# A change to a kernel

A Trainium2 kernel in raw Bass. Each change is traced through the code before it is run; then its result is given, and at the end why.

## The inputs

From the reference program:

~~~python
D_MODEL = 1024
BATCH = 1
SEQ = 512
DEPTH = 1
HEAD_DIM = 64
MIX_WIDTH = D_MODEL
ATTN_WIDTH = MIX_WIDTH // 2
ATTN_Q_HEADS = ATTN_WIDTH // HEAD_DIM
ATTN_KV_HEADS = 2
KV_WIDTH = ATTN_KV_HEADS * HEAD_DIM
WINDOW = 128
ATTN_BLOCK = 128
RWKV_WIDTH = MIX_WIDTH // 4
RWKV_HEADS = RWKV_WIDTH // HEAD_DIM
DECAY_LORA = 64
ICLR_LORA = 64
RWKV_LN_EPS = 64e-5
GLA_VAL_WIDTH = MIX_WIDTH // 4
GLA_HEADS = 4
GLA_VAL_DIM = GLA_VAL_WIDTH // GLA_HEADS
GLA_KEY_WIDTH = GLA_VAL_WIDTH // 2
GLA_KEY_DIM = GLA_KEY_WIDTH // GLA_HEADS
GLA_GATE_LORA = 16
GLA_GATE_NORMALIZER = 16.0
GLA_CHUNK = 64
IN_SPLITS = (ATTN_WIDTH, KV_WIDTH, KV_WIDTH, ATTN_WIDTH,
             3 * RWKV_WIDTH, RWKV_WIDTH,
             GLA_KEY_WIDTH, GLA_KEY_WIDTH, GLA_VAL_WIDTH, GLA_VAL_WIDTH)
IN_WIDTH = 2 * ATTN_WIDTH + 2 * KV_WIDTH + 4 * RWKV_WIDTH + 2 * GLA_KEY_WIDTH + 2 * GLA_VAL_WIDTH
NORM_EPS = 1e-6
DEPTH_2 = 2
N_META = 16
BLOCK_Q = 128
ROPE_THETA = 10000.0
RMS_EPS = 1e-6
def setup_inputs(seed=0):
    out = dict(first_inputs(seed))
    for name, value in second_inputs(seed + 1).items():
        if name != "x":
            out[name + "_2"] = value
    return out
def setup_inputs(seed=0):
    import zlib
    import numpy as np
    out = dict(_drawn_inputs(seed))
    spreads = {}
    factors = {'attn_sinks': 4.357,
     'rwkv_mu_w': 8.0,
     'rwkv_a0': 4.001,
     'rwkv_k_k': 5.165,
     'rwkv_k_a': 2.887,
     'rwkv_ln_w': 3.394,
     'rwkv_ln_b': 4.687,
     'gla_gk_b': 3.448,
     'gla_norm_w': 3.373,
     'da_lambda_q1_2': 8.0,
     'da_subln_2': 3.265,
     'dsa_norm_2': 4.327,
     'dsa_idx_k_norm_2': 5.623,
     'ffn_norm_2': 2.877,
     'ffn_conv_b_2': 2.923}
    for name, (base, spread) in spreads.items():
        noise = np.random.default_rng([zlib.crc32(name.encode()), seed]).standard_normal(out[name].shape)
        drawn = base * np.exp(spread * noise) if base else spread * noise
        out[name] = __import__('jax').numpy.asarray(drawn.astype(out[name].dtype))
    for name, factor in factors.items():
        out[name] = (out[name] * factor).astype(out[name].dtype)
    return out
~~~

## The kernel

This version passes the check below. Parts that the changes do not touch are left out, as marked.

~~~python
import math
from contextlib import ExitStack
import numpy as np
from concourse import mybir
P = 128
D = 1024
KT = D // P
T1 = 512
META = 16
T2 = T1 + META
HALF = T2 // 2
KEEP = META - 4
TK = T2 - KEEP
HALF_K = TK // 2
# ... lines 15 to 17 left out
W_RING = 4
SPLIT = 2
BIG = 1e30
# ... lines 21 to 36 left out
N_OUT = 8
# ... lines 38 to 45 left out
S_DA = S_OUT1 + N_OUT
# ... lines 47 to 54 left out
def build(nc, ins, out_t):
# ... lines 56 to 75 left out
        def link(self, ins):
            self.did(ins)
            self.settle()
    psum = ctx.enter_context(nc.psum_tensor("banks", [P, 8, 512], F32))
# ... lines 80 to 82 left out
    ones = sb("ones", [P, P])
# ... lines 84 to 86 left out
    rs = sb("rs", [P, T2])
# ... lines 88 to 90 left out
    stat2 = sb("stat2", [P, 8])
    nlam = stat2[:, 4:5]
    eps_col = stat2[:, 7:8]
# ... lines 94 to 102 left out
    hn_raw = first.enter_context(nc.sbuf_tensor("hn_raw", [P, KT * (T2 + 1)], F32))
    hn1 = hn_raw[:, 0:KT * T2].rearrange("p (k t) -> p k t", k=KT)
    h1 = hn_raw[:, 0:KT * (T1 + 1)].rearrange("p (k t) -> p k t", k=KT)
# ... lines 106 to 263 left out
    otok = arena2[:, rope_at:rope_at + 5 * D].rearrange("p (n m) -> p n m", n=5)
# ... lines 265 to 278 left out
    KEYS = slice(META, T2)
    LATER = slice(P, T2)
    NL = T2 - P
    k_own, k_rs, k_inv = (prob_more[:, j, KEYS] for j in range(3))
# ... lines 283 to 302 left out
        return prob_flat[:, j, :]
    def dsa_prob(v, c):
        return prob_flat[:, v % 4 * 2 + c, :] if v % 4 < 2 else prob_more[:, (v % 4 - 2) * 2 + c, :]
    w_loaded = [sem(f"w_loaded{r}") for r in range(RING)]
# ... lines 307 to 313 stand in the diff
                   r_prod r_masked r_tokps r_toksb
        r_n0 r_nready r_tps r_tsb r_xps x_upd r_wps r_wsb r_wtsb r_mps r_ups r_usb r_kps r_sps r_ssb r_dps r_dsb r_yps r_ysb
                r_done x1_done
            rope_in rope_read rope_done v_ch v_tr v_tok a_sc a_max a_exp a_prob a_tr a_pt a_pv a_o
            hd_sq hd_sum hd_var hd_std hd_tr o_last_tr o_last_hi o_last hd_done res_done u_evac conv_done silu_done a_ready
            w_hi_done w_split_d w_negated sq_used x_hi o_hi o_split prod_done a_hi_done final_done y_sum
                    i_sc i_relu i_acc sel_done sel_spread q_last""".split()
    scattered = [sem(f"scattered{i}") for i in range(2)]
    S = {n: sem(n) for n in names}
    block = ctx.enter_context(nc.Block())
    def bank(b, n=T1):
        return psum[:, b, 0:n]
    def pair(g, parts=P):
        return psum[0:parts, 2 * (g % 3):2 * (g % 3) + 2, 0:HALF]
    def halves(v):
        return v.rearrange("p (a b) -> p a b", a=2)
    def kept_pair(g):
        return psum[:, 2 * (g % 3):2 * (g % 3) + 2, 0:HALF_K]
# ... lines 332 to 335 left out
    def in_bank(item):
        return bank(item % 8 if item < ALONE else 4 + (item - ALONE) % 2)
# ... lines 338 to 380 left out
    EPS = 1e-6
# ... lines 382 to 393 left out
    IDX_AT = {7: (0, 4), 8: (4, 8), 9: (8, 10), 10: (10, 12), 11: (12, 14), 12: (14, 16)}
    def idx_step(g, k):
        if g not in IDX_AT:
            return None
        first, end = IDX_AT[g]
# ... lines 399 to 433 left out
    def w_turn(n):
        return (n - S_DA) % W_RING, 16 * ((n - S_DA) // W_RING + 1)
    def split_at(n):
        r = w_turn(n)[0]
        return w_hi[:, r, :], w_lo[:, r, :]
    END = (slice(META, META + T1 // 2), slice(META + T1 // 2, T2))
    def tokens(v):
        return slice((0, KEEP, META)[max(0, v - 4)], T2)
# ... lines 442 to 447 left out
    def tensor_block2(pe):
# ... lines 449 to 453 left out
        ALL = ((0, HALF), (HALF, T2))
# ... lines 455 to 463 left out
        def norm_sum(v, parts=ALL):
# ... lines 465 to 467 left out
            last.then_inc(S["norm_sum"], 1)
        def project(s0, groups, v, free, after=None, parts=ALL, between=None, parts_of=None, pair_of=lambda g: g):
            for g in groups:
                w = slot(s0 + g)
                free(g)
                for k in range(KT):
                    if g == 0:
                        pe.wait_ge(S["hn_ready"], hn_base(v) + k + 1)
                    last = both(pair_of(g), w, (hn_hi, hn_lo), k, k, k == 0, k == KT - 1, parts_of(g) if parts_of else parts)
                    if k == KT - 1:
                        last.then_inc(S["slot_used"], 1)
# ... lines 479 to 623 left out
        def da_output():
# ... lines 625 to 632 left out
            for k in range(KT):
                pe.wait_ge(S["o_split"], k + 1)
                for g in range(2):
                    last = both(g, w[g], (o_hi, o_lo), k, k, k == 0, k == KT - 1)
                    if k == KT - 1:
                        last.then_inc(S["slot_used"], 1)
                if k + 2 < KT:
                    output_transposes(k + 2)
        def residual(s0, base, first_free, parts=ALL, first=0):
            for g in range(first, KT):
# ... lines 643 to 651 left out
                last.then_inc(S["slot_used"], 1)
        def residual_read(g, base):
            pe.wait_ge(S["res_done"], base + (7, 8, 6)[g])
        def ffn(i, v, s_up, s_down, base, up_parts=ALL, down_parts=ALL):
# ... lines 656 to 662 left out
            for g in range(KT - i):
# ... lines 664 to 667 left out
                for part in range(3):
# ... lines 669 to 673 left out
                    last.then_inc(S["slot_used"], 1)
                    n += 1
        pe.wait_ge(S["once_act"], 1)
# ... lines 677 to 696 left out
        first_two = [[w.rearrange("p (k m) -> p k m", k=KT) for w in split_at(S_DA + g)] for g in range(2)]
        def weight_rests(k, last):
            for g in range(2):
# ... lines 700 to 703 left out
                if last:
                    ins_.then_inc(S["slot_used"], 1)
        for g in range(2):
            pe.wait_ge(hi_loaded[g], 16)
        for k in range(KT):
            pe.wait_ge(S["hn_ready"], hn_base(2) + k + 1)
# ... lines 710 to 718 left out
        norm_sum(2)
        project(S_DA, range(2, N_DA), 2, da_free, da_after, between=first_da_scores)
        da_scores(2)
        v_transpose(7, 0)
        pe.wait_ge(S["once_dve"], 3)
# ... lines 724 to 729 left out
        def dsa_free(g):
# ... lines 731 to 733 left out
            if g == 7:
                pe.wait_ge(S["once_dve"], 9)
            g -= 3
            if g < G_QI:
                pe.wait_ge(S["once_dve"], 4)
            elif g < G_Q:
                pe.wait_ge(S["rope_read"], 8 + (g - G_QI) // 2 + 1)
            elif g < G_V:
                pe.wait_ge(S["rope_read"], 10 + (g - G_Q) // 2 + 1)
            else:
# ... lines 744 to 750 stand in the diff
            for k in range(KT):
                r = slice(32 * (k % 4), 32 * (k % 4) + 32)
                last = mm(psum[r, 5, 0:NL], wi_w[:, k, :], h[:, k, LATER], start=k < 4, stop=k >= 4)
            last.then_inc(S["once_pe"], 1)
        def index_weights_turned():
            pe.wait_ge(S["once_dve"], 6)
# ... lines 757 to 759 left out
        def index_key_folded():
            pe.wait_ge(S["once_dve"], 7)
            mm(psum[:, 7, 0:T1], fold[:, :], k_own, start=True, stop=True).then_inc(S["once_pe"], 1)
        def index_scores(g, k):
# ... lines 764 to 775 left out
            else:
                for b in range(2):
                    pe.wait_ge(scattered[b], 128 * 5)
                pe.wait_ge(S["once_dve"], 9)
# ... lines 780 to 807 left out
        def last_sum(a):
            pe.wait_ge(S["sq_used"], (KT - 1) * 5 - 1)
            mm(psum[:, 6 + a, 0:T1 // 2], ones[:, :], square_sum(6)[:, END[a]], start=True, stop=False)
            pe.wait_ge(S["norm_sq"], KT * 7 + a)
            mm(psum[:, 6 + a, 0:T1 // 2], ones[:, :], square(6, KT - 1)[:, END[a]], start=False, stop=True).then_inc(S["norm_sum"], 1)
        pe.wait_ge(S["res_done"], 24 + KT - 3)
        w = []
        for a in range(2):
            o = psum[:, 2 * ((KT - 1) % 3) + a, 0:T1 // 2]
            for k in range(FT):
                if a == 0 and k % 8 == 0:
                    w.append(slot(N_SLOTS - 3 + k // 8))
                mm(o, w[k // 8][0][:, k % 8, :], a_hi[:, k, END[a]], start=k == 0, stop=False)
                mm(o, w[k // 8][0][:, k % 8, :], a_lo[:, k, END[a]], start=False, stop=False)
                last = mm(o, w[k // 8][1][:, k % 8, :], a_hi[:, k, END[a]], start=False, stop=k == FT - 1)
                if a == 1 and k == 3:
                    last_sum(0)
            last.then_inc(S["slot_used"], 1)
        last_sum(1)
    def pool_block2(pool):
        g = nc.gpsimd
        def high_load(n):
            if n >= N_SLOTS:
                return
            if n >= S_DA + W_RING:
                pool.wait_ge(S["slot_used"], n - W_RING + 1)
            g.dma_start(split_at(n)[0], ins["weights"][n]).then_inc(hi_loaded[w_turn(n)[0]], 16)
        def low_sum(n):
            if n >= N_SLOTS:
                return
            pool.wait_ge(S["w_negated"], n - S_DA + 1)
            g.dma_start(split_at(n)[1], ins["weights"][n], accum_op=ALU.add).then_inc(lo_summed[w_turn(n)[0]], 16)
        def square_added(k):
            pool.wait_ge(S["norm_sq"], 2 * KT + k + 1)
# ... lines 842 to 852 left out
        pool.wait_ge(S["hn_ready"], 3 * KT)
        for n in range(S_DA, S_DA + W_RING):
            high_load(n)
        for k in range(KT):
            if k % 2 == 0:
                if k == 0:
                    low_sum(S_DA)
                if k < 6:
# ... lines 861 to 871 stand in the diff
            high_load(n + W_RING)
            if n > S_DA:
                low_sum(n + W_RING - 1)
            if n - S_DSA in SUMS_AT:
                rope_sums(SUMS_AT.index(n - S_DSA) + 10)
    def weight_high(act, n):
        if n >= N_SLOTS:
            return
        if n < S_DA:
            act.wait_ge(S["slot_used"], n - SPLIT + 1 if n >= S_SPLIT + SPLIT else S_IN1)
            act.wait_ge(*ring_loaded(n))
            nc.scalar.activation(ring_hi(n), ring_slot(n), ACT.Copy).then_inc(S["w_hi_done"], 1)
            return
        r, count = w_turn(n)
        act.wait_ge(hi_loaded[r], count)
        if n < S_DA + W_RING:
            act.wait_ge(S["slot_used"], S_DA)
        nc.scalar.activation(split_at(n)[1], split_at(n)[0].bitcast(F32), ACT.Copy, scale=-1.0).then_inc(S["w_negated"], 1)
    def act_block2(act, st):
        A = nc.scalar.activation
# ... lines 892 to 894 left out
        def ahead(n):
            weight_high(act, n + W_RING - 1)
        def norm_tile(v, k, gain):
            t = tokens(v)
            if v < 6:
                A(hn_hi[:, k, t], h[:, k, t], ACT.Identity, scale=gain(k)).then_inc(S["x_hi"], 1)
            if k >= 3:
                act.wait_ge(S["sq_used"], (KT - 1) * (v - 2) + k - 2)
            A(square(v, k)[:, t], h[:, k, t], ACT.Square).then_inc(S["norm_sq"], 1)
# ... lines 904 to 912 stand in the diff
                    ahead(s0 + parts * g + part)
                act.wait_ge(S["res_done"], base + g + 1)
                norm_tile(v, g, gain)
# ... lines 916 to 932 left out
        def da_exps(v):
# ... lines 934 to 937 left out
            for c in range(2):
                if hd is None:
                    dst, src = halves(prob(v, c)), psum[:, 2 * c:2 * c + 2, 0:HALF]
                else:
                    dst, src = prob(v, c)[:, 0:keys(n)], psum[:, 2 * (v % 2) + c, 0:keys(n)]
                A(dst, src, ACT.Exp, bias=stat[:, v % 4, c:c + 1], scale=-1.0, accum_out=esum[:, 2 * v + c:2 * v + c + 1]).then_inc(S["a_exp"], 1)
        def da_attention():
# ... lines 945 to 963 left out
            def root(batch, a, b):
                act.wait_ge(S["hd_var"], batch + 1)
                A(oroot[:, a:b], oroot[:, a:b], ACT.Sqrt).then_inc(S["hd_std"], 1)
            def high(j):
                output_high(j, 0, ACT.Identity, scale=stat2[:, 5:6])
# ... lines 969 to 976 left out
            last_high(0, ACT.Identity, scale=stat2[:, 5:6])
# ... lines 978 to 983 left out
        def dsa_exps(v):
            p, n = DSA_UNITS[v]
            for c in range(1 if p is None else 2):
                act.wait_ge(S["a_max"], DA_N + 2 * v + c + 1)
                x = dsa_prob(v, c)[:, 0:T2 if p is None else keys(n)]
                last = A(x, x, ACT.Exp, bias=stat[:, v % 4, c:c + 1], scale=-1.0, accum_out=stat[:, v % 4, 2 + c:3 + c])
            last.then_inc(S["a_exp"], 1)
        def dsa_attention():
# ... lines 992 to 1001 left out
            def high(first, end):
                for p in range(first, end):
# ... lines 1004 to 1013 left out
        def ffn(i, v, s_up):
            t = tokens(v + 1)
# ... lines 1016 to 1027 left out
            product_high(FT - 1)
        act.wait_ge(S["meta_in"], 16)
        for k in range(KT):
            act.wait_ge(S["x1_done"], k + 1)
# ... lines 1032 to 1037 stand in the diff
            return kz[:, m // 2, :]
        for i in range(8):
            if i:
                ahead(S_DA + 2 * i)
# ... lines 1042 to 1044 left out
            ahead(S_DA + 2 * i + 1)
        scatter(7, 3, to_k)
        for g in range(16, N_DA):
# ... lines 1048 to 1050 left out
            ahead(S_DA + g)
        da_attention()
        residual(3, S_DAO, 1, 0, lambda k: col("ffn_norm", k))
        act.dma_start(cosT, ins["cosT"]).then_inc(S["rope_in"], 16)
        act.dma_start(sinT, ins["sinT"]).then_inc(S["rope_in"], 16)
# ... lines 1056 to 1067 stand in the diff
                    dsa_exps(v)
            ahead(S_DSA + g)
            for u in range(*IDX_AT.get(g + 1, (0, 0))):
                act.wait_ge(S["i_sc"], u + 1)
                for c in range(2):
                    if u >= 2:
                        act.wait_ge(S["i_acc"], 2 * (u - 2) + c + 1)
                    A(idx_relu(u, c), idx_bank(u, c), ACT.Relu, scale=0.125).then_inc(S["i_relu"], 1)
# ... lines 1076 to 1078 left out
                    act.dma_start(sel[16 * j:16 * j + 16, 3, :], sel[0:16, 3, :]).then_inc(S["sel_spread"], 16)
            if g > G_V:
                to_tokens(g - G_V - 1)
        to_tokens(7)
# ... lines 1083 to 1101 stand in the diff
        nc.vector.tensor_tensor(ring_lo(n), ring_slot(n), ring_hi(n).bitcast(F32), ALU.subtract).then_inc(S["w_split_d"], 1)
    def vector_block2(ve, st):
        V = nc.vector
        def norm_tile(v, k, gain):
            t = tokens(v)
            if v < 6:
                ve.wait_ge(S["x_hi"], KT * v + k + 1)
                V.scalar_tensor_tensor(out=hn_lo[:, k, t], in0=h[:, k, t], scalar=gain(k), in1=hn_hi[:, k, t].bitcast(F32),
                                       op0=ALU.mult, op1=ALU.subtract).then_inc(S["hn_ready"], 1)
            if k and v > 2:
                ve.wait_ge(S["norm_sq"], KT * v + k + 1)
                if k > 1:
                    ve.wait_ge(S["sq_used"], (KT - 1) * (v - 2) + k - 1)
# ... lines 1115 to 1123 stand in the diff
        def tables_times(f):
            st.did(V.tensor_scalar(cosT, cosT, f, None, ALU.mult))
            st.link(V.tensor_scalar(sinT, sinT, f, None, ALU.mult))
        rs2 = halves(rs[:, :])
        cos2, sin2 = halves(cosT), halves(sinT)
        def rope(i, s0, g):
            ve.wait_ge(S["slot_used"], s0 + g + 2)
# ... lines 1131 to 1150 left out
        def da_values():
# ... lines 1152 to 1155 left out
            for j in range(8):
# ... lines 1157 to 1161 left out
                ve.wait_ge(S["slot_used"], S_DA + 16 + j + 1)
# ... lines 1163 to 1178 left out
        def da_last_queries():
# ... lines 1180 to 1184 left out
            last.then_inc(S["once_dve"], 1)
        def da_soft(v):
            hd, n = DA_UNITS[v]
            ve.wait_ge(S["a_sc"], v + 1)
            if hd is None:
                V.tensor_reduce(stat[:, v % 4, 0:2], psum[:, 0:4, 0:HALF].rearrange("p (c a) t -> p c a t", c=2), AX.XY, ALU.min).then_inc(S["a_max"], 1)
# ... lines 1191 to 1201 left out
        def da_attention():
# ... lines 1203 to 1225 left out
            def scale(hd):
# ... lines 1227 to 1264 left out
        def dsa_soft(v):
# ... lines 1266 to 1269 left out
            if p is None:
                V.tensor_tensor_reduce(out=halves(dsa_prob(v, 0)), in0=psum[:, 2 * (v % 2):2 * (v % 2) + 2, 0:HALF], in1=halves(sel[:, 3, :]),
                                       scale=-0.125, scalar=BIG, op0=ALU.add, op1=ALU.min, accum_out=stat[:, v % 4, 0:1]).then_inc(S["a_max"], 2)
            else:
                bias = sel[:, n - 1, 0:keys(n)] if n else causalf[:, :]
# ... lines 1275 to 1316 left out
        def residual(v, s0, parts, base, gain=None, groups=KT):
            for g in range(groups):
                ve.wait_ge(S["slot_used"], s0 + parts * (g + 1))
                x = h[:, g, tokens(v)]
# ... lines 1321 to 1327 left out
        def ffn(i, v, s_up, s_down, base, gain=None):
# ... lines 1329 to 1331 left out
            t = tokens(v + 1)
# ... lines 1333 to 1336 left out
            for g in range(N_UP):
                n = N_UP * i + g
                ve.wait_ge(S["slot_used"], s_up + g + 1)
                if i == 0:
                    V.tensor_tensor(halves(u_in[:, g % 4, 2:T2 + 2]), pair(g), rs2, ALU.mult).then_inc(S["u_evac"], 1)
                else:
                    V.tensor_tensor(halves(u_in[:, g % 4, KEEP + 2:T2 + 2]), kept_pair(g), halves(rs[:, KEEP:T2]), ALU.mult).then_inc(S["u_evac"], 1)
# ... lines 1344 to 1352 left out
                    ve.wait_ge(S["conv_done"], n + 1)
                    V.tensor_tensor(c, u_c[:, (g - 1) % 4, t], c, ALU.mult).then_inc(S["prod_done"], 1)
                elif g:
# ... lines 1356 to 1364 stand in the diff
                st.did(V.scalar_tensor_tensor(out=y1(g), in0=y1(g), scalar=small[:, 16 + g:17 + g], in1=rs[:, 0:T1], op0=ALU.mult, op1=ALU.mult))
            if 0 < g <= KT:
                ve.wait_ge(S["dve_step"], scaled + g)
# ... lines 1368 to 1370 left out
        ve.wait_ge(S["once_act"], 1)
        st.link(V.tensor_tensor(stat2[:, 4:5], stat2[:, 3:4], stat2[:, 2:3], ALU.subtract))
        st.did(V.tensor_scalar(stat2[:, 4:5], stat2[:, 4:5], -LAMBDA_INIT, None, ALU.add))
        st.link(V.tensor_scalar(stat2[:, 5:6], col("subln"), 1.0 - LAMBDA_INIT, None, ALU.mult))
        norm_scale(2)
        ve.wait_ge(S["rope_in"], 48)
        st.did(V.scalar_tensor_tensor(out=cosT, in0=cosT, scalar=-0.125, in1=rs[:, :], op0=ALU.mult, op1=ALU.mult))
        st.link(V.scalar_tensor_tensor(out=sinT, in0=sinT, scalar=-0.125, in1=rs[:, :], op0=ALU.mult, op1=ALU.mult))
        for i in range(8):
            if i == 4:
                tables_times(-8.0)
            rope(i, S_DA, 2 * i)
            if i == 0:
                V.tensor_tensor(wi_w, wi_w, col("dsa_norm", 0, 8).rearrange("p (k o) -> p k o", o=1).to_broadcast([P, KT, 32]), ALU.mult).then_inc(S["once_dve"], 1)
# ... lines 1385 to 1391 left out
        ve.wait_ge(S["rope_in"], 80)
        ve.wait_ge(S["slot_used"], S_DSA + 1)
        V.tensor_scalar(k_own, bank(0), col("idx_norm"), col("half_sign"), ALU.mult, ALU.mult).then_inc(S["once_dve"], 1)
# ... lines 1395 to 1404 stand in the diff
        V.tensor_tensor(wch[:, LATER], psum[:, 5, 0:NL], rs[:, LATER], ALU.mult).then_inc(S["once_dve"], 1)
        ve.wait_ge(S["once_dve"], 4)
        V.tensor_tensor(k_own, k_own, k_rs, ALU.mult).then_inc(S["once_dve"], 1)
# ... lines 1408 to 1410 left out
        V.tensor_copy(ki2[:, KEYS], bank(7)).then_inc(S["once_dve"], 1)
        for n, w in TILES[1:]:
            last = V.tensor_scalar(wtok[0:w, n - 1, :], psum[0:w, 3, 8 * (n - 1):8 * n], 8.0 ** -0.5, None, ALU.mult)
        last.then_inc(S["once_dve"], 1)
        ve.wait_ge(S["once_dve"], 9)
# ... lines 1416 to 1463 left out
        for j in range(8):
            ve.wait_ge(S["slot_used"], S_DSA + G_V + j + 1)
# ... lines 1466 to 1474 left out
        residual(5, S_DSAO, 1, 16, lambda k: col("ffn_norm", 8 + k))
        ffn(1, 5, S_UP1, S_DOWN1, 24)
        last = KT - 1
# ... lines 1478 to 1488 stand in the diff
                    V.tensor_tensor(h[:, k, END[a]], h[:, k, END[a]], rs[:, END[a]], ALU.mult).then_inc(S["final_done"], 1)
                else:
# ... lines 1491 to 1500 stand in the diff
        sp.dma_start(c_col, ins["c_col"]).then_inc(S["c_in"], 16)
        for k, half in ((0, "x_in"), (4, "x_in_2")):
            sp.dma_start(h[:, k:k + 4, META:T2], ins["xT"][:, k:k + 4, :]).then_inc(S[half], 16)
        for r in range(RING):
            if r == 4:
                sp.dma_start(cols[:, :], ins["columns"]).then_inc(S["params_in"], 16)
            sp.dma_start(ring[:, r, :], ins["weights"][r]).then_inc(w_loaded[r], 16)
        def refill(n):
            if n < S_IN1 + RING1:
                sp.wait_ge(S["slot_used"], n - RING + 1)
            elif n < S_SPLIT + RING1:
                sp.wait_ge(S["slot_used"], n - RING1 + 1)
            else:
                sp.wait_ge(*split_of(n - RING1))
            sp.dma_start(ring_slot(n), ins["weights"][n]).then_inc(ring_loaded(n)[0], 16)
        for n in range(RING, S_IN1):
            refill(n)
        sp.dma_start(lora1, ins["lora1"]).then_inc(S["lora_in"], 16)
        for n in range(S_IN1, S_IN1 + 6):
            refill(n)
        sp.dma_start(lora2, ins["lora2"]).then_inc(S["c_in"], 16)
        sp.dma_start(cond, ins["cond"]).then_inc(S["cond_in"], 16)
        sp.dma_start(ident[:, :], ins["ident"]).then_inc(S["tables_in"], 16)
        sp.dma_start(alibi, ins["alibi"]).then_inc(S["tables_in"], 16)
        for n in range(S_IN1 + 6, S_IN1 + 10):
            refill(n)
        sp.dma_start(h[:, :, 0:META], ins["metaT"]).then_inc(S["meta_in"], 16)
        for dst, name in ((bones, "bones"), (causalf[:, :], "causalf"), (rmask[:, :], "rmask"),
                          (lvlmask[:, :, :], "lvlmask"), (glamask[:, :, :], "glamask"), (diagmask[:, :], "diagmask"), (gblock[:, :], "gblock"),
                          (reset64[:, :], "reset64"), (reset128[:, :], "reset128")):
            sp.dma_start(dst, ins[name]).then_inc(S["consts_in"], 16)
        for n in range(S_IN1 + 10, S_DA):
            refill(n)
            j = n - S_IN1 - 19
            if 0 <= j < N_GATE:
                if j:
                    sp.wait_ge(S["gate_used"], j)
                sp.dma_start(gate_w, ins["gate_w"][j]).then_inc(S["gate_in"], 16)
        def dsa_scatter(i):
            sp.wait_ge(S["rope_done"], i + 1)
            for r in range(4):
                m = 4 * ((i - 8) % 2 if i < 10 else (i - 10) % 4) + r
                dst = (qi_sb if i < 10 else qs if i < 14 else kz)[:, m // 2, :]
                for half, src in enumerate((rope_t(i, 0), rope_t(i, 3))):
                    at = 64 * (m % 2) + 32 * half
                    t = LATER if i < 10 else slice(0, T2)
                    sp.dma_start(dst[at:at + 32, t], src[32 * r:32 * r + 32, t]).then_inc(scattered[i % 2], 16)
        for i in range(8, 18):
            dsa_scatter(i)
        def store(a, k, end):
            sp.wait_ge(S["final_done"], (KT + 1) * a + 1 + end)
            sp.dma_start(out_t[:, k:end, END[a].start - META:END[a].stop - META], h[:, k:end, END[a]]).then_inc(S["out_stored"], 16)
        for a in range(2):
            for k in range(0, KT, 4 - 2 * a):
                store(a, k, k + 4 - 2 * a)
        sp.wait_ge(S["out_stored"], 16 * 6)
    @block.tensor
    def _(pe):
# ... lines 1559 to 1569 left out
        def norm_sums1():
            for k in range(KT):
                pe.wait_ge(S["norm_sq"], k + 1)
                last = mm(bank(1), ones[:, :], hn1[:, k, 0:T1], start=k == 0, stop=k == KT - 1)
            last.then_inc(S["norm_sum"], 1)
        pe.wait_ge(S["zero_cols"], 1)
        norm_sums1()
        def ada_columns(q):
            pe.wait_ge(S["ada_copied"], q + 1)
            for j in range(4):
                last = mm(psum[:, (6, 7, 3, 2)[q], j:j + 1], ada_row[:, q, j * P:(j + 1) * P], ones[:, 0:1], start=True, stop=True)
            last.then_inc(S["ada_cols"], 1)
        pe.wait_ge(S["c_silu"], 1)
        for q in range(4):
# ... lines 1584 to 1589 left out
            last.then_inc(S["slot_used"], 4)
# ... lines 1591 to 1600 left out
        def in1(item, g, between=None):
            w = split_slot(S_IN1 + g)
            free_bank(item)
            for k in range(KT):
                if g == 1:
                    pe.wait_ge(S["hn_ready"], KT + k + 1)
                last = three(in_bank(item), w, k, h1_hi(k), h1_lo(k), k == 0, k == KT - 1)
                if k == KT - 1:
                    last.then_inc(S["slot_used"], 1)
# ... lines 1610 to 1612 left out
        for k in range(KT):
            pe.wait_ge(S["hn_ready"], k + 1)
            mm(bank(0), w[:, k, :], h1[:, k, 1:T1 + 1], start=k == 0, stop=False)
        pe.wait_ge(S["lora_in"], 16)
# ... lines 1617 to 1619 left out
        last.then_inc(S["slot_used"], 1)
        pe.wait_ge(S["shift_diff"], KT)
        pe.wait_ge(S["lora_scaled"], KT)
# ... lines 1623 to 1628 left out
        pe.wait_ge(S["c_in"], 32)
        for j in range(5):
            free_bank(8 + j)
            mm(bank((8 + j) % 8), lora2[:, j, :], (low if j < 4 else glow), start=True, stop=True).then_inc(S["lora_done"], 1)
# ... lines 1633 to 1789 left out
        for j in range(2):
            pe.wait_ge(S["g_ovar"], 2 + j + 1)
            spread_columns(bank(6 + j), g_cols[:, 8 * j:8 * j + 8]).then_inc(S["g_osum"], 1)
# ... lines 1793 to 1907 left out
        for g in range(N_OUT):
            w = split_slot(S_OUT1 + g)
            for j, k in enumerate(MIX_ORDER):
                if g == 0:
                    pe.wait_ge(S["hn_ready"], 2 * KT + j + 1)
                last = three(bank(OUT_BANKS[g]), w, k, mix_hi(k), mix_lo(k), j == 0, j == KT - 1)
            last.then_inc(S["slot_used"], 1)
            if g == N_OUT - 2:
                pe.wait_ge(S["once_dve"], 1)
                pe.wait_ge(S["norm_sq"], KT + 1)
                mm(psum[:, OUT_BANKS[0], 0:2], ones[:, :], stat2[:, 0:2], start=True, stop=True).then_inc(S["once_pe"], 1)
        pe.wait_ge(S["y_sum"], KT - 2)
        mm(bank(1), ones[:, :], hn1[:, 0, 0:T1], start=True, stop=False)
        pe.wait_ge(S["norm_sq"], 2 * KT)
        mm(bank(1), ones[:, :], hn1[:, KT - 1, 0:T1], start=False, stop=True).then_inc(S["norm_sum"], 1)
        tensor_block2(pe)
    @block.gpsimd
    def _(pool):
# ... lines 1926 to 1937 left out
        pool.wait_ge(S["slot_used"], S_IN1 + N_IN1)
# ... lines 1939 to 1957 left out
    def _(act):
        A = nc.scalar.activation
        st = Steps(act, S["act_step"])
        act.wait_ge(S["c_in"], 16)
        act.wait_ge(S["zero_cols"], 2)
        st.link(A(eps_col, ones[:, 0:1], ACT.Copy, scale=EPS))
        A(c_pad[:, :, 0:1], c_col.rearrange("p (k o) -> p k o", o=1), ACT.Silu).then_inc(S["c_silu"], 1)
        for k in range(KT):
            if k % 4 == 0:
# ... lines 1967 to 1973 stand in the diff
        for k in range(KT):
            act.wait_ge(S["hn_ready"], k + 1)
            A(h1_hi(k), h1[:, k, 1:T1 + 1], ACT.Copy).then_inc(S["x_hi"], 1)
        weight_high(act, S_SPLIT)
        weight_high(act, S_SPLIT + 1)
        def take(item):
            if item == 1:
                act.wait_ge(S["slot_used"], S_SPLIT)
            elif item < 8 and item != 0:
                act.wait_ge(S["slot_used"], S_IN1 + item)
# ... lines 1984 to 1987 left out
            else:
                act.wait_ge(S["slot_used"], S_IN1 + item - 6 + 1)
# ... lines 1990 to 1992 left out
        def ahead(g):
            act.wait_ge(S["slot_used"], S_IN1 + g + 1)
            weight_high(act, S_IN1 + g + SPLIT)
# ... lines 1996 to 2011 left out
        for j in range(2):
            take(8 + j)
            evac(sg[:, j, :], 8 + j, ACT.Sigmoid, bias=col("w0", j)).then_inc(done, 1)
        for j in range(2):
            take(10 + j)
            evac(asig[:, j, :], 10 + j, ACT.Sigmoid, bias=col("a0", j)).then_inc(done, 1)
        take(12)
        evac(gz, 12, ACT.Identity, bias=col("gk_b")).then_inc(done, 1)
        for j in range(4):
# ... lines 2021 to 2023 left out
            if j == 0:
                act.wait_ge(S["g_absz"], 1)
                st.link(A(norm_tmp[:, 0:T1], norm_tmp[:, 0:T1], ACT.Exp))
                A(norm_tmp[:, 0:T1], norm_tmp[:, 0:T1], ACT.Ln, bias=1.0).then_inc(S["g_ln"], 1)
        act.wait_ge(S["v1_trans"], 1)
        A(v1tok, psum[:, 7, 0:512].rearrange("p (a b) -> p a b", a=4), ACT.Copy).then_inc(S["v1_tok"], 1)
        def s1_exp(u):
# ... lines 2031 to 2037 left out
            A(small[:, o + 6:o + 8], small[:, o + 6:o + 8], ACT.Exp).then_inc(S["s1_exp"], 1)
# ... lines 2039 to 2047 left out
        def late(j):
# ... lines 2049 to 2051 left out
            evac(dst, ALONE + j, scale=f).then_inc(done, 1)
        def g_power(lv):
            act.wait_ge(S["g_diff"], lv + 1)
            A(g_e(lv), g_e(lv), ACT.Exp, scale=1.0 / 16).then_inc(S["g_exp"], 1)
        act.wait_ge(S["cond_in"], 16)
        A(cond, cond, ACT.Silu).then_inc(S["c_silu"], 1)
# ... lines 2058 to 2072 left out
        A(g_d[:, 1, :], g_d[:, 1, :], ACT.Exp, scale=1.0 / 16).then_inc(S["g_exp"], 1)
        A(g_d[:, 0, :], g_b, ACT.Exp, scale=1.0 / 16).then_inc(S["g_exp"], 1)
# ... lines 2075 to 2087 left out
        A(r_dec, sg, ACT.Copy, scale=-math.exp(-0.5)).then_inc(S["r_pointwise"], 1)
        act.wait_ge(S["r_inputs"], 1)
        A(r_e[:, E_DOWN], r_b, ACT.Exp, scale=-1.0)
        A(r_e[:, E_UP], r_b, ACT.Exp).then_inc(S["r_pointwise"], 1)
# ... lines 2092 to 2097 left out
        A(r_cols[:, 0:16], r_cols[:, 0:16], ACT.Sqrt).then_inc(S["r_pointwise"], 1)
        act.wait_ge(S["r_inputs"], 3)
        A(r_e[:, E_DEC], r_dec, ACT.Exp).then_inc(S["r_pointwise"], 1)
# ... lines 2101 to 2106 left out
        for j in range(2):
            act.wait_ge(S["g_ovar"], j + 1)
            A(g_cols[:, 8 * j:8 * j + 8], g_cols[:, 8 * j:8 * j + 8], ACT.Sqrt).then_inc(S["g_osq"], 1)
# ... lines 2110 to 2125 left out
        for i in range(2):
            act.wait_ge(S["r_wps"], 2 + 2 * i + 2)
            r_copy(r_wt, i, 1, scale=-1.0).then_inc(S["r_wsb"], 1)
# ... lines 2129 to 2143 left out
        for i in range(2):
            act.wait_ge(S["r_norm_dve"], i + 3)
            A(r_cols[:, 16 + 8 * i:24 + 8 * i], r_cols[:, 16 + 8 * i:24 + 8 * i], ACT.Sqrt).then_inc(S["r_norm_act"], 1)
# ... lines 2147 to 2152 left out
        for g in range(N_OUT):
            act.wait_ge(S["slot_used"], S_OUT1 + g + 1)
            if g + SPLIT < N_OUT:
                weight_high(act, S_OUT1 + g + SPLIT)
            if g < N_OUT - 1:
                A(y1(g), bank(OUT_BANKS[g]), ACT.Copy)
            A(hn1[:, g, 0:T1], bank(OUT_BANKS[g]), ACT.Square).then_inc(S["norm_sq"], 1)
# ... lines 2160 to 2172 stand in the diff
        V = nc.vector
# ... lines 2174 to 2183 stand in the diff
        ve.wait_ge(S["params_in"], 16)
        for q in range(4):
            k = 2 * q
            ve.wait_ge(S["ada_cols"], q + 1)
            st.link(V.tensor_tensor(ada[:, 4 * q:4 * q + 4], psum[:, (6, 7, 3, 2)[q], 0:4], col("ada_b", 4 * q, 4), ALU.add))
            st.link(V.scalar_tensor_tensor(out=small[:, 8 + k:10 + k], in0=ada[:, 4 * q + 2:4 * q + 4], scalar=1.0, in1=col("norm_pre", k, 2), op0=ALU.add, op1=ALU.mult))
            for j in range(2):
                V.tensor_scalar(h1[:, k + j, 1:T1 + 1], h1[:, k + j, 1:T1 + 1], small[:, 8 + k + j:9 + k + j], ada[:, 4 * q + j:4 * q + j + 1],
                                ALU.mult, ALU.add).then_inc(S["hn_ready"], 1)
            if q:
                ve.wait_ge(S["hn_ready"], k)
                for j in (k - 2, k - 1):
                    V.tensor_tensor(zb_d(j), h1[:, j, 0:T1], h1[:, j, 1:T1 + 1], ALU.subtract).then_inc(S["shift_diff"], 1)
        ve.wait_ge(S["hn_ready"], KT)
        for k in range(KT - 2, KT):
            V.tensor_tensor(zb_d(k), h1[:, k, 0:T1], h1[:, k, 1:T1 + 1], ALU.subtract).then_inc(S["shift_diff"], 1)
        ve.wait_ge(S["lora_in"], 16)
        for k in range(KT):
            V.tensor_scalar(loraW[:, k, 0:64], loraW[:, k, 0:64], col("mu_w", k), None, ALU.mult)
            V.tensor_scalar(loraW[:, k, 64:P], loraW[:, k, 64:P], col("mu_a", k), None, ALU.mult).then_inc(S["lora_scaled"], 1)
        weight_low(ve, S_SPLIT)
        ve.wait_ge(S["slot_used"], S_SPLIT)
        ve.wait_ge(S["shift_diff"], KT)
        for k in range(KT):
            ve.wait_ge(S["x_hi"], k + 1)
            V.tensor_tensor(h1_lo(k), h1[:, k, 1:T1 + 1], h1_hi(k).bitcast(F32), ALU.subtract).then_inc(S["hn_ready"], 1)
# ... lines 2210 to 2216 left out
        def gate_sum(j):
            ve.wait_ge(S["c_silu"], 2)
            ve.wait_ge(S["gate_in"], 16 * (j + 1))
            if j:
                ve.wait_ge(S["gate_used"], j)
            V.tensor_tensor_reduce(out=gate_w, in0=gate_w, in1=cond, scale=1.0, scalar=0.0,
                                   op0=ALU.mult, op1=ALU.add, accum_out=ada[:, N_ADA + j:N_ADA + j + 1]).then_inc(S["gate_used"], 1)
# ... lines 2224 to 2226 left out
        V.scalar_tensor_tensor(out=norm_tmp[:, 0:T1], in0=gz, scalar=-1.0, in1=gz, op0=ALU.mult, op1=ALU.min).then_inc(S["g_absz"], 1)
        weight_low(ve, S_IN1 + 7 + SPLIT)
        ve.wait_ge(S["g_ln"], 1)
        st.link(V.scalar_tensor_tensor(out=gz, in0=gz, scalar=0.0, in1=norm_tmp[:, 0:T1], op0=ALU.min, op1=ALU.subtract))
# ... lines 2231 to 2349 left out
        V.reciprocal(r_cols[:, 0:16], r_cols[:, 0:16]).then_inc(S["r_inputs"], 1)
# ... lines 2351 to 2436 left out
            V.tensor_tensor(mix_lo(k), mix[:, k, :], mix_hi(k).bitcast(F32), ALU.subtract).then_inc(S["hn_ready"], 1)
# ... lines 2438 to 2617 left out
~~~

## The check

Each version is built for the chip and then run in the instruction-level simulator with its race detector on. The run must end, and the outputs must be finite and agree with the reference within bounds. A version can fail by a data race, a semaphore race, a deadlock, NaN or inf, wrong values, a read of memory that it has not written, or a refusal by the build. The simulator fills memory that was never written with NaN and refuses most reads of bytes that still belong to an earlier tile.

## Change 1, to the kernel above

~~~diff
--- before.py
+++ after.py
@@ -307,7 +307,7 @@
     hi_loaded = [sem(f"hi_loaded{r}") for r in range(W_RING)]
     lo_summed = [sem(f"lo_summed{r}") for r in range(W_RING)]
     names = """once_dve once_pe once_act r_sums r_pointwise r_inputs r_norm_pe r_norm_dve r_norm_act slot_used params_in x_in consts_in meta_in out_stored dve_step act_step
-        c_in c_silu x_in_2 cond_in ada_copied ada_cols lora_in gate_in gate_used norm_sq norm_sum norm_var norm_std hn_ready shift_diff lora_scaled
+        c_in c_silu x_in_2 cond_in ada_copied ada_cols lora_in gate_in gate_used norm_sq norm_sum  norm_std hn_ready shift_diff lora_scaled
         lora_done in1_evac zeroed zero_cols
         s1_scores s1_soft s1_exp s1_prob s1_trans s1_pt s1_pv s1_out v1_trans v1_tok
         g_absz g_ln g_cum g_diff tables_in g_exp g_lvl g_score g_taken g_zero g_tr g_trc g_qk g_sc g_sd g_ops g_ost g_osq g_osum g_ovar g_done
@@ -744,7 +744,7 @@
                 pe.wait_ge(S["v_ch"], 8 + g + (g == N_DSA - 4) - G_V + 1)
         def index_key_sums():
             pe.wait_ge(S["once_act"], 2)
-            pe.wait_ge(S["norm_var"], 5)
+            pe.wait_ge(S["norm_std"], 5)
             mm(psum[:, 6, 0:T1], ones[:, :], prob1(0)[:, KEYS], start=True, stop=True).then_inc(S["once_pe"], 1)
         def index_weights():
             pe.wait_ge(S["once_dve"], 2)
@@ -861,11 +861,11 @@
                     low_sum(S_DA + 1 + k // 2)
             if k:
                 square_added(k)
-        pool.wait_ge(S["norm_var"], 3)
+        pool.wait_ge(S["norm_std"], 3)
         g.memset(da_qlast, 0.0).then_inc(S["zeroed"], 1)
         for n in range(S_DA, N_SLOTS):
             if n == S_DSA + 6:
-                pool.wait_ge(S["norm_var"], 5)
+                pool.wait_ge(S["norm_std"], 5)
                 g.memset(qlast, 0.0).then_inc(S["zeroed"], 1)
             if n == S_DSAO:
                 output_rests(8)
@@ -904,9 +904,8 @@
         def norm_root(v):
             act.wait_ge(S["norm_sum"], v + 1)
             r = halves(rs[:, tokens(v)])
-            A(r, psum[:, 6:8, 0:HALF if v < 5 else HALF_K], ACT.Sqrt, scale=1.0 / D, bias=eps_col).then_inc(S["norm_std"], 1)
-            if v == 2:
-                A(stat2[:, 6:7], ones[:, 0:1], ACT.Exp)
+            st.link(A(r, psum[:, 6:8, 0:HALF if v < 5 else HALF_K], ACT.Ln, scale=1.0 / D, bias=eps_col))
+            A(r, r, ACT.Exp, scale=-0.5).then_inc(S["norm_std"], 1)
         def residual(v, s0, parts, base, gain=None, groups=KT):
             for g in range(groups):
                 for part in range(parts):
@@ -1032,6 +1031,7 @@
             norm_tile(2, k, lambda k: col("da_norm", k))
             if k == 3:
                 weight_high(act, S_DA + W_RING - 1)
+        A(stat2[:, 6:7], ones[:, 0:1], ACT.Ln)
         def to_plain_q(m):
             return qs[:, m // 2, :]
         def to_k(m):
@@ -1056,12 +1056,14 @@
         ffn(0, 3, S_UP0)
         residual(4, S_DOWN0, 3, 8, lambda k: col("dsa_norm", k))
         ahead(S_DSA)
+        A(stat2[:, 6:7], ones[:, 0:1], ACT.Ln)
         act.wait_ge(S["slot_used"], S_DSA + 1)
         A(prob1(0)[:, KEYS], bank(0), ACT.Square).then_inc(S["once_act"], 1)
         norm_root(4)
         ahead(S_DSA + 1)
         act.wait_ge(S["once_dve"], 5)
-        A(k_inv, k_inv, ACT.Sqrt).then_inc(S["once_act"], 1)
+        st.link(A(k_inv, k_inv, ACT.Ln, bias=eps_col))
+        A(k_inv, k_inv, ACT.Exp, scale=-0.5).then_inc(S["once_act"], 1)
         for g in range(2, N_DSA):
             if g == N_DSA - 1:
                 for v in range(2):
@@ -1083,19 +1085,22 @@
         dsa_attention()
         residual(5, S_DSAO, 1, 16, lambda k: col("ffn_norm", 8 + k))
         ffn(1, 5, S_UP1)
-        A(stat2[:, 6:7], ones[:, 0:1], ACT.Sqrt)
+        A(stat2[:, 6:7], ones[:, 0:1], ACT.Ln)
         residual(6, S_DOWN1, 3, 24, groups=KT - 1)
         for k in range(KT - 1):
             A(h[:, k, META:T2], h[:, k, META:T2], ACT.Identity, scale=col("final_norm", k)).then_inc(S["x_hi"], 1)
         act.wait_ge(S["sq_used"], (KT - 1) * 4 + KT - 3)
         def last_root(a):
             act.wait_ge(S["norm_sum"], 7 + a)
-            A(rs[:, END[a]], psum[:, 6 + a, 0:T1 // 2], ACT.Sqrt, scale=1.0 / D, bias=eps_col).then_inc(S["norm_std"], 1)
+            r = rs[:, END[a]]
+            st.link(A(r, psum[:, 6 + a, 0:T1 // 2], ACT.Ln, scale=1.0 / D, bias=eps_col))
+            A(r, r, ACT.Exp, scale=-0.5).then_inc(S["norm_std"], 1)
         for a in range(2):
             act.wait_ge(S["res_done"], 24 + KT + a)
             A(square(6, KT - 1)[:, END[a]], h[:, KT - 1, END[a]], ACT.Square).then_inc(S["norm_sq"], 1)
             if a == 0:
                 last_root(0)
+                A(stat2[:, 6:7], ones[:, 0:1], ACT.Ln)
         last_root(1)
     def weight_low(ve, n):
         ve.wait_ge(S["w_hi_done"], n - S_SPLIT + 1)
@@ -1115,9 +1120,6 @@
                 V.tensor_tensor(square_sum(v)[:, t], square_sum(v)[:, t], square(v, k)[:, t], ALU.add).then_inc(S["sq_used"], 1)
         def norm_scale(v):
             ve.wait_ge(S["norm_std"], v + 1)
-            r = rs[:, tokens(v)]
-            V.reciprocal(r, r).then_inc(S["norm_var"], 1)
-            ve.wait_ge(S["norm_var"], v + 1)
         def scale_tables():
             st.did(V.tensor_tensor(cosT, cosT, rs[:, :], ALU.mult))
             st.link(V.tensor_tensor(sinT, sinT, rs[:, :], ALU.mult))
@@ -1356,9 +1358,11 @@
                     product_rest(g // 2 - 1)
             product_rest(FT - 1)
             residual(v + 1, s_down, 3, base, gain, KT - i)
+        ve.wait_ge(S["slot_used"], S_DA)
+        for n in range(S_DA, S_DA + W_RING - 1):
+            ve.wait_ge(hi_loaded[w_turn(n)[0]], 16)
+            V.tensor_scalar(split_at(n)[1], split_at(n)[0].bitcast(F32), -1.0, None, ALU.mult).then_inc(S["w_negated"], 1)
         ve.wait_ge(S["norm_std"], 2)
-        V.reciprocal(rs[:, 0:T1], rs[:, 0:T1]).then_inc(S["norm_var"], 1)
-        ve.wait_ge(S["norm_var"], 2)
         scaled = st.n
         for g in range(KT + 2):
             if g < KT:
@@ -1395,10 +1399,8 @@
         st.link(V.tensor_tensor(k_rs, rs[:, KEYS], rs[:, KEYS], ALU.mult))
         scale_tables()
         ve.wait_ge(S["once_pe"], 2)
-        st.link(V.scalar_tensor_tensor(out=k_inv, in0=bank(6), scalar=1.0 / P, in1=k_rs, op0=ALU.mult, op1=ALU.mult))
-        V.tensor_scalar(k_inv, k_inv, EPS, None, ALU.add).then_inc(S["once_dve"], 1)
+        V.scalar_tensor_tensor(out=k_inv, in0=bank(6), scalar=1.0 / P, in1=k_rs, op0=ALU.mult, op1=ALU.mult).then_inc(S["once_dve"], 1)
         ve.wait_ge(S["once_act"], 3)
-        st.link(V.reciprocal(k_inv, k_inv))
         st.did(V.tensor_tensor(k_rs[0:64], cosT[0:64, KEYS], k_inv[0:64], ALU.mult))
         st.link(V.tensor_tensor(k_rs[64:P], sinT[64:P, KEYS], k_inv[64:P], ALU.mult))
         ve.wait_ge(S["once_pe"], 3)
@@ -1478,11 +1480,8 @@
         def last_residual(a):
             ve.wait_ge(S["slot_used"], N_SLOTS - 2 + a)
             V.tensor_tensor(h[:, last, END[a]], h[:, last, END[a]], psum[:, 2 * (last % 3) + a, 0:T1 // 2], ALU.add).then_inc(S["res_done"], 1)
-        def last_inverse(a):
+        def final(a, tiles):
             ve.wait_ge(S["norm_std"], 7 + a)
-            V.reciprocal(rs[:, END[a]], rs[:, END[a]]).then_inc(S["final_done"], 1)
-        def final(a, tiles):
-            ve.wait_ge(S["final_done"], a * (KT + 1) + 1)
             for k in tiles:
                 if k < KT - 1:
                     ve.wait_ge(S["x_hi"], KT * 6 + k + 1)
@@ -1491,10 +1490,8 @@
                     V.scalar_tensor_tensor(out=h[:, k, END[a]], in0=h[:, k, END[a]], scalar=col("final_norm", k), in1=rs[:, END[a]],
                                            op0=ALU.mult, op1=ALU.mult).then_inc(S["final_done"], 1)
         last_residual(0)
-        last_inverse(0)
         final(0, range(KT))
         last_residual(1)
-        last_inverse(1)
         final(1, range(KT))
     @block.sync
     def _(sp):
@@ -1967,7 +1964,8 @@
                 act.wait_ge(S["x_in_2" if k else "x_in"], 16)
             A(hn1[:, k, 0:T1], h[:, k, META:T2], ACT.Square).then_inc(S["norm_sq"], 1)
         act.wait_ge(S["norm_sum"], 1)
-        A(rs[:, 0:T1], bank(1), ACT.Sqrt, scale=1.0 / D, bias=eps_col).then_inc(S["norm_std"], 1)
+        st.link(A(rs[:, 0:T1], bank(1), ACT.Ln, scale=1.0 / D, bias=eps_col))
+        A(rs[:, 0:T1], rs[:, 0:T1], ACT.Exp, scale=-0.5).then_inc(S["norm_std"], 1)
         for q in range(4):
             act.wait_ge(S["slot_used"], 4 * q + 4)
             A(ada_row[:, q, :], psum[:, 2 + q, :], ACT.Copy).then_inc(S["ada_copied"], 1)
@@ -2160,13 +2158,11 @@
             if g == N_OUT - 2:
                 act.wait_ge(S["once_pe"], 1)
                 A(stat2[:, 2:4], psum[:, OUT_BANKS[0], 0:2], ACT.Exp).then_inc(S["once_act"], 1)
-                A(stat2[:, 6:7], ones[:, 0:1], ACT.Sqrt)
+                A(stat2[:, 6:7], ones[:, 0:1], ACT.Ln)
         A(y1(N_OUT - 1), bank(OUT_BANKS[N_OUT - 1]), ACT.Copy)
-        weight_high(act, S_DA)
         act.wait_ge(S["norm_sum"], 2)
-        A(rs[:, 0:T1], bank(1), ACT.Sqrt, scale=1.0 / D, bias=eps_col).then_inc(S["norm_std"], 1)
-        for n in range(S_DA + 1, S_DA + W_RING - 1):
-            weight_high(act, n)
+        st.link(A(rs[:, 0:T1], bank(1), ACT.Ln, scale=1.0 / D, bias=eps_col))
+        A(rs[:, 0:T1], rs[:, 0:T1], ACT.Exp, scale=-0.5).then_inc(S["norm_std"], 1)
         act_block2(act, st)
     @block.vector
     def _(ve):
@@ -2174,10 +2170,9 @@
         st = Steps(ve, S["dve_step"])
         V.memset(ones[:, :], 1.0).then_inc(S["zero_cols"], 1)
         V.memset(c_pad, 0.0).then_inc(S["zero_cols"], 1)
+        ve.wait_ge(S["norm_sum"], 1)
+        V.memset(h1[:, :, 0:1], 0.0)
         ve.wait_ge(S["norm_std"], 1)
-        V.memset(h1[:, :, 0:1], 0.0)
-        V.reciprocal(rs[:, 0:T1], rs[:, 0:T1]).then_inc(S["norm_var"], 1)
-        ve.wait_ge(S["norm_var"], 1)
         for k in range(KT):
             st.did(V.tensor_tensor(h1[:, k, 1:T1 + 1], h[:, k, META:T2], rs[:, 0:T1], ALU.mult))
         st.settle()
~~~

### Trace

1. The diff, in order.
   - The name `norm_var` leaves the semaphore list.
   - PE `index_key_sums` and two Pool waits move from `norm_var` to `norm_std` (bank 6, `da_qlast`, `qlast`).
   - `norm_root` becomes Ln, link, Exp on `rs` from banks 6 and 7.
   - Warm-up writes of `stat2[:, 6:7]` change function or place.
   - `k_inv` becomes Ln and Exp on ACT.
   - `last_root` becomes Ln and Exp.
   - `norm_scale` loses its reciprocal.
   - Three weight negations move from ACT to Vector (`w_lo`, `w_negated`).
   - The Vector side of `k_inv` loses the EPS add and a reciprocal.
   - `last_inverse` goes, with one `final_done` increment and one wait.
   - The first norm and the x1 norm use Ln and Exp; the `h1` memset moves behind `norm_sum`.

2. Arithmetic of the root. The old pair gave 1/sqrt(s/D + eps). The new pair gives exp(-0.5 ln(s/D + eps)), the same quantity. The Trainium skill's ScalarE page gives `func(scale * in + bias)` for an ACTIVATE, so the eps column enters before Ln. The Exp reads what Ln wrote in place. `st.link` puts an increment and a `settle` between the two, and `norm_std` rises only on the Exp. A waiter therefore sees the finished value.

3. Counts of `norm_std`. The first norm gives 1, the x1 norm 2, `norm_root(2)` 3, `norm_root(3)` 4 and `norm_root(4)` 5. The old `norm_var` rose once per norm in the same sequence, so thresholds 3 and 5 name the same norms. For bank 6, `norm_std` at 5 follows the Ln that read banks 6 and 7, so PE's matmul into bank 6 does not meet that read.

4. Pool's memset of `da_qlast` at `norm_std` 3. Could Vector still be using those bytes? The third root needs `norm_sum` 3. PE issues `norm_sum(2)` after waiting `hn_base(2) + k + 1` for k = 0 to 7, so Vector's tile work of that norm is over. What remains ahead of `norm_scale(2)` is a few `stat2` columns. For `qlast`, Pool at n = S_DSA+6 has also passed slot_used >= S_DSA+6 in the previous trip.

5. `k_inv`. Vector writes `bank(6)/P * k_rs` with one `once_dve` increment, as the EPS add had before. ACT waits `once_dve` 5, runs Ln with `eps_col` (EPS = 1e-6), links, then Exp with -0.5 raises `once_act` to 3. Vector waits for 3 before multiplying. The value and both counts agree.

6. The first norm. The memset of `h1[:, :, 0:1]` lies in `hn_raw` over the squares in `hn1`. `norm_sum` 1 is raised by PE's last matmul over them, so the readers are done. The zero column is read later by Vector in `zb_d(j)`, behind `st.settle()` and waits on `hn_ready`, which later Vector instructions raise; the skill's tensor page calls VectorE's queue strict FIFO. That read is covered.

7. Negations on Vector. `ve.wait_ge(S["slot_used"], S_DA)` keeps the old guard on the bytes of `w_lo`. For n = S_DA, +1, +2 it waits `hi_loaded[0..2]` at 16 and raises `w_negated` to 1, 2, 3. Pool's loads need only `hn_ready` 24 and carry no slot wait for those n. The fourth increment is ACT's `weight_high(act, S_DA + 3)`, after `x1_done` 4. The line raising `x1_done` is left out. It appears to belong to Vector's x1 loop, which follows the negations. Pool's `low_sum(S_DA+3)` at k = 4 waits 4, and ACT reaches it with `sq_used` 1 from Pool's k = 1. Nothing printed makes a cycle here.

8. `final_done`, old count. `last_inverse(0)` raised it to 1. `final(0, range(KT))` added 8, giving 9. `last_inverse(1)` gave 10, which is exactly the old wait `a * (KT + 1) + 1` at a = 1. `final(1, ...)` gave 18.

9. `final_done`, new count. Both `last_inverse` calls are gone. In `final` each k takes one branch, and each branch carries one `then_inc(S["final_done"], 1)`. The half a = 0 gives 1 to 8 and the half a = 1 gives 9 to 16. No other printed instruction raises it. Total: 16.

10. Who consumes that count? SP's `store` waits `(KT + 1) * a + 1 + end`, and no hunk touches it.
    - a = 0, end 4: 5, met by the fifth tile.
    - a = 0, end 8: 9, met only by the first tile of the second half.
    - a = 1, end 2: 9 + 1 + 2 = 12, met.
    - a = 1, end 4: 14, met.
    - a = 1, end 6: 16, met by the very last increment.
    - a = 1, end 8: 9 + 1 + 8 = 18.
    Does 18 ever come? The semaphore stops at 16. SP never issues the sixth store, and the final `out_stored` wait for 96 stands behind it.

11. Do the shifted waits expose stale data before that? Each is later than needed: at 5 tiles 0 to 3 are done, at 9 all of half 0, at 12 four tiles of half 1 where two are stored. They are late rather than early, so no store races with its tile.

12. The tail of ACT. `last_root(0)` writes `rs[:, END[0]]` and `last_root(1)` writes `rs[:, END[1]]`, which are disjoint halves. Vector reads each after `norm_std` 7 + a. The warm-up Ln writes only `stat2[:, 6:7]`, beside `eps_col` at column 7 and not over it.

13. Weighing. The Ln/Exp rewrite and the moved negations hold on the printed lines. The certain fault is the count: SP waits for 18 on a semaphore that ends at 16, on every schedule, after all compute is done. The forecast is a run that never ends, with SP stuck at its last store.

Verdict before the run: it deadlocks (chance of passing: 3 in 100).

### Result

The version deadlocked.

~~~text
DeadlockException: Deadlock detected!
simulate(): machine quiescent with 5 timeline(s) still parked — deadlock:
  Core 0: SP is stuck at I-277 (DMACopy, kernel.py:1549): final_done (Sem247) is 16 and must be >= 18. Everything found on this core that adds to it has run; DVE I-20023 (TensorScalarPtr, kernel.py:1490) is the last in program order.
  Core 0: PE is stuck at I-20032 (EventSemaphore, just after kernel.py:812): barrier_Pool_Activation_PE_DVE_SP_release (Sem97) is 0 and must be >= 1. PL I-20039 (EventSemaphore) would add 4, but comes 1 instruction after I-20038, where PL is stuck.
  Core 0: PL is stuck at I-20038 (EventSemaphore, just after kernel.py:839): barrier_Pool_Activation_PE_DVE_SP_gather (Sem96) is 3 and must be >= 4. SP I-20035 (Drain, just after kernel.py:1549) would add 1, but comes 2 instructions after I-277, where SP is stuck.
  Core 0: ACT is stuck at I-20030 (EventSemaphore, just after kernel.py:1097): barrier_Pool_Activation_PE_DVE_SP_release (Sem97) is 0 and must be >= 1. PL I-20039 (EventSemaphore) would add 4, but comes 1 instruction after I-20038, where PL is stuck.
  Core 0: DVE is stuck at I-20034 (EventSemaphore, just after kernel.py:1490): barrier_Pool_Activation_PE_DVE_SP_release (Sem97) is 0 and must be >= 1. PL I-20039 (EventSemaphore) would add 4, but comes 1 instruction after I-20038, where PL is stuck.
~~~

## Trying a fix

Step 10 found this fault: SP's DMACopy waits for `final_done` at 18 in `store`, and the semaphore rests at 16 because both `last_inverse` increments are gone. The barrier lines of PE, PL, ACT and DVE follow from SP. The wait must become `KT * a + end`: 4, 8, 10, 12, 14, 16.

~~~diff
--- before.py
+++ after.py
@@ -1546,5 +1546,5 @@
             dsa_scatter(i)
         def store(a, k, end):
-            sp.wait_ge(S["final_done"], (KT + 1) * a + 1 + end)
+            sp.wait_ge(S["final_done"], KT * a + end)
             sp.dma_start(out_t[:, k:end, END[a].start - META:END[a].stop - META], h[:, k:end, END[a]]).then_inc(S["out_stored"], 16)
         for a in range(2):
~~~

Each store now waits for exactly the tiles it reads: half 0 raises 1 to 8, half 1 raises 9 to 16, and the last store waits for 16. All six stores can then issue, so `out_stored` reaches 96. The tighter waits leave no slack, but each covers its own tiles. The remaining risk is a fault that only the end of the run exposes, such as values outside the bounds after the Ln and Exp rewrite. Chance of passing: 88 in 100.

The patched version passed the check.

The patched version passed, so the run ends and the outputs agree within bounds; it was not run on a chip. The patch cures the fault: each `store` waits for exactly the tiles that it reads, with no added order and nothing of the change given up. After the change `store` is the one printed place that still waits on this semaphore, so no other needs mending. The hunks of the change were tested together, so none is proven alone.

## Why change 1 failed

The rule comes from the code: a `wait_ge` threshold must not exceed the total that its producers reach. Before the change, each `last_inverse` call supplied one increment ahead of its half's tiles, and the term `(KT + 1) * a + 1` in `store` counted those increments together with the tiles of the first half.

A chip would be harmed too (not run): the Trainium skill's page on debugging hangs names an unsatisfiable semaphore wait as a usual cause of a hang, and output tiles 6 and 7 of the second half would never be stored.

The trace in hindsight. The forecast before the run was right, and steps 9 and 10 decided it; both hold. Step 7 rested partly on a left-out line, the one that raises `x1_done`, and on the left-out body of `square_added`. The first result settles that doubt about progress: the message shows Vector past its last tile, and PE, Pool and ACT all in the closing barrier, so the moved negations blocked nothing. The patched version changes only the wait in `store`, so its pass shows that the outputs stay within the bounds with the Ln/Exp root and the `k_inv` rewrite in place.

To carry over. When a change deletes an instruction that increments a semaphore, list every remaining wait on that semaphore, including those on engines the diff does not touch, and recompute each threshold from the count that the semaphore now has once the awaited work is done. A threshold above the new total never passes, and one below it may name other work than before.
